# A change to a kernel

A Trainium2 kernel in Tile. Each change is traced through the code before it is run; then its result is given, and at the end why.

## The inputs

From the reference program:

~~~python
D_MODEL = 1024
BATCH = 1
SEQ = 2048
DEPTH = 2
N_MIXERS = 2
N_GLA = (DEPTH + 1) // N_MIXERS
N_RWKV = DEPTH // N_MIXERS
GLA_HEADS = 4
GLA_KEY_WIDTH = D_MODEL // 2
GLA_VAL_WIDTH = D_MODEL
GLA_DK = GLA_KEY_WIDTH // GLA_HEADS
GLA_DV = GLA_VAL_WIDTH // GLA_HEADS
GLA_GATE_RANK = 16
GLA_GATE_NORMALIZER = 16.0
GLA_CHUNK = 64
GLA_IN = 2 * GLA_KEY_WIDTH + 2 * GLA_VAL_WIDTH + GLA_GATE_RANK
RWKV_HEAD = 64
RWKV_WIDTH = D_MODEL
RWKV_HEADS = RWKV_WIDTH // RWKV_HEAD
RWKV_DECAY_RANK = 64
RWKV_ICLR_RANK = 64
RWKV_IN = 4 * RWKV_WIDTH + RWKV_DECAY_RANK + RWKV_ICLR_RANK
RMS_EPS = 1e-6
GN_EPS = 64e-5
kernel_name = "hybrid_gla_rwkv7_interleaved"
_first_inputs = setup_inputs
_narrow_inputs = setup_inputs
~~~

The reference program's inputs, by name, type and shape:

~~~text
x: float32 [1, 2048, 1024]
gla_pre_norm: float32 [1, 1024]
gla_w_in: float32 [1, 1024, 3088]
gla_w_alpha_up: float32 [1, 16, 512]
gla_b_alpha: float32 [1, 512]
gla_head_norm: float32 [1, 256]
gla_w_out: float32 [1, 1024, 1024]
gla_post_norm: float32 [1, 1024]
rwkv_pre_norm: float32 [1, 1024]
rwkv_w_in: float32 [1, 1024, 4224]
rwkv_mu: float32 [1, 4224]
rwkv_w0: float32 [1, 1024]
rwkv_w_decay_up: float32 [1, 64, 1024]
rwkv_a0: float32 [1, 1024]
rwkv_w_iclr_up: float32 [1, 64, 1024]
rwkv_k_k: float32 [1, 1024]
rwkv_k_a: float32 [1, 1024]
rwkv_r_k: float32 [1, 16, 64]
rwkv_ln_w: float32 [1, 1024]
rwkv_ln_b: float32 [1, 1024]
rwkv_w_out: float32 [1, 1024, 1024]
rwkv_post_norm: float32 [1, 1024]
~~~

## The kernel

This version passes the check below. Parts that the changes do not touch are left out, as marked.

~~~python
import math
from contextlib import ExitStack
import concourse.bass as bass
import concourse.tile as tile
from concourse import mybir
from concourse._compat import with_exitstack
F32 = mybir.dt.float32
F32R = mybir.dt.float32r
AF = mybir.ActivationFunctionType
ALU = mybir.AluOpType
PSUM = bass.MemoryType.PSUM
DRAM = bass.MemoryType.DRAM
P = 128
T = 2048
D = 1024
NK = D // P
HALF = 1024
NH = T // HALF
TB = 512
NTB = HALF // TB
C = 64
NC_ = TB // C
GH, GDK, GDV = 4, 128, 256
SC = 128
NS = TB // SC
NHP = 8
RMS_EPS = 1e-6
GN_EPS = 64e-5
KAPPA = math.exp(-0.5)
_INS = ["x", "gla_pre_norm", "gla_w_in", "gla_w_alpha_up", "gla_b_alpha", "gla_head_norm", "gla_w_out",
        "gla_post_norm", "rwkv_pre_norm", "rwkv_w_in", "rwkv_mu", "rwkv_w0", "rwkv_w_decay_up", "rwkv_a0",
        "rwkv_w_iclr_up", "rwkv_k_k", "rwkv_k_a", "rwkv_r_k", "rwkv_ln_w", "rwkv_ln_b", "rwkv_w_out",
        "rwkv_post_norm"]
_OUTS = [((1, T, D), "float32")]
class Trunk:
    def __init__(self, ctx, tc, ins, out):
        self.tc, self.nc, self.i, self.out = tc, tc.nc, ins, out
        self.sb = ctx.enter_context(tc.tile_pool(name="sb", bufs=1))
        self.pp = ctx.enter_context(tc.tile_pool(name="pp", bufs=1, space=PSUM))
        self.dr = ctx.enter_context(tc.tile_pool(name="dr", bufs=1, space=DRAM))
        self.n = 0
        self.last = {}
    BUFS = dict(R=4, ws=1, wh=2, wl=2, A=5, ra=3, ve=5, BK=5, bk=1, kx=3, rx=3, vx=2, sg=2, bv=2, ts=2, s=1, ce=1,
                a=1, kkx=1, sq=1, y=1, y2=1, AD=1, L=1, Tl=1, TD=1, TT=1, pp=1, wt=1, T=1, wa=1, up=2, st=4, cs=4, s1=8)
    PB = dict(pj=2, tp=2, x=1, ch=2, y=1)
    def t(self, tag, *shape, dt=F32):
        self.n += 1
        return self.sb.tile([P, *shape], dt, tag=tag, name=f"{tag}_{self.n}", bufs=self.BUFS[tag])
    def const(self, name, shape, dt=F32):
        return self.sb.tile(shape, dt, tag=name, name=name, bufs=1)
    def ps(self, tag, shape):
        self.n += 1
        return self.pp.tile(shape, F32, tag=tag, name=f"ps_{tag}_{self.n}", bufs=self.PB[tag])
    def mm(self, out, lhsT, rhs, start=True, stop=True):
        return self.nc.tensor.matmul(out, lhsT, rhs, start=start, stop=stop)
    def order(self, key, ins):
        prev = self.last.get(key)
        if prev is not None:
            self.tc.add_manual_dep(ins.ins, prev.ins.name,
                                   mybir.DependencyInfo(mybir.DependencyClass.NoSync, mybir.DependencyReason.DATA),
                                   reason="accumulation groups of one bank")
        self.last[key] = ins
    def mm3(self, out, lh, ll, rh, rl, nk, lsel, rsel, key=None, first=True, last=True):
        n = 3 * nk
        j = 0
        for k in range(nk):
            for a, b in ((lh, rh), (lh, rl), (ll, rh)):
                ins = self.mm(out, lsel(a, k), rsel(b, k), start=first and j == 0, stop=last and j == n - 1)
                if key is not None:
                    self.order(key, ins)
                j += 1
    def split(self, src, hi, lo):
        g = self.nc.gpsimd
        g.tensor_scalar(hi, src, 1.0, 0.0, op0=ALU.mult, op1=ALU.add)
        g.tensor_sub(lo, src, hi.bitcast(F32))
    def wblock(self, src, a, b):
        nc = self.nc
        w = a * b
        hi = self.t("wh", 1024, dt=F32R)
        lo = self.t("wl", 1024, dt=F32R)
        st = self.t("ws", 1024)[:, :w]
        nc.sync.dma_start(st.rearrange("p (k c) -> p k c", k=a), src.rearrange("(k p) c -> p k c", p=P))
        self.split(st, hi[:, :w], lo[:, :w])
        return (hi[:, :w].rearrange("p (k c) -> p k c", k=a), lo[:, :w].rearrange("p (k c) -> p k c", k=a))
    def setup(self):
        nc, i = self.nc, self.i
        g = nc.gpsimd
        nc.scalar.preload_act_table_set("natural_log_exp_and_others")
        ident = self.ident = self.const("ident", [P, P])
        g.memset(ident, 0.0)
        g.affine_select(out=ident, in_=ident, compare_op=ALU.not_equal, fill=1.0, base=0, pattern=[[-1, P]],
                        channel_multiplier=1)
        mk = self.mask = self.const("mask", [P, P])
        g.memset(mk, 1.0)
        for h in (0, 64):
            g.affine_select(out=mk[h:h + 64, 0:64], in_=mk[h:h + 64, 0:64], compare_op=ALU.is_gt, fill=0.0, base=0,
                            pattern=[[1, 64]], channel_multiplier=-1)
            g.affine_select(out=mk[h:h + 64, 64:128], in_=mk[h:h + 64, 64:128], compare_op=ALU.is_ge, fill=0.0,
                            base=0, pattern=[[1, 64]], channel_multiplier=-1)
        gm = self.gmask = self.t("AD", P)
# ... lines 101 to 117 left out
        X = mybir.AxisListType.X
# ... lines 119 to 128 left out
        rows = self.t("L", 1024)
# ... lines 130 to 157 left out
        self.x1 = [self.dr.tile([HALF, D], F32, tag=f"x1_{h}", name=f"x1_{h}", bufs=1) for h in range(NH)]
        self.h2 = [self.dr.tile([HALF, D], F32, tag=f"h2_{h}", name=f"h2_{h}", bufs=1) for h in range(NH)]
        self.ys = [[self.dr.tile([D, HALF], F32, tag=f"ys_{l}_{h}", name=f"ys_{l}_{h}", bufs=1) for h in range(NH)]
                   for l in range(2)]
    def rstd(self, ss, n):
        nc = self.nc
        w = ss.shape[1]
        u = self.t("s1", 8)
        nc.vector.tensor_scalar(u[:, 0:w], ss, 1.0 / n, RMS_EPS, op0=ALU.mult, op1=ALU.add)
        r = self.t("s1", 8)
        nc.gpsimd.tensor_tensor(r[:, 0:w], u[:, 0:w], self.nhalf.broadcast_to([P, w]), op=ALU.pow)
        return r[:, 0:w]
    def prenorm(self, src, gb, done):
        nc = self.nc
        hi = self.t("R", NK, TB, dt=F32R)
        lo = self.t("R", NK, TB, dt=F32R)
        done.append((hi, lo))
        n = 0
        for j in range(4):
            cols = slice(j * P, (j + 1) * P)
            xt = self.t(("bk", "L")[j % 2], D)
            nc.sync.dma_start(xt, src[cols, :])
            ss = self.t("s1", 8)
            nc.scalar.activation(lo[:, :, cols], xt.rearrange("p (k c) -> p k c", k=NK), AF.Square,
                                 accum_out=ss[:, 0:1])
            r = self.rstd(ss[:, 0:1], D)
            for kg in range(2):
                c2 = slice(kg * TB, (kg + 1) * TB)
                nc.vector.scalar_tensor_tensor(xt[:, c2], xt[:, c2], r, gb[kg], op0=ALU.mult, op1=ALU.mult)
            for kg in range(2):
                yield 0.2 + 0.1 * n
                tp = self.ps("tp", [P, 4, P])
                n += 1
# ... lines 191 to 195 left out
    def transposed(self, src, done):
        nc = self.nc
        n = 0
        for tb in range(NTB):
            hi = self.t("R", NK, TB, dt=F32R)
            lo = self.t("R", NK, TB, dt=F32R)
            for j in range(4):
                r0 = tb * TB + j * P
                xt = [self.t(t, TB) for t in ("kx", "rx")]
                for kg in range(2):
                    nc.sync.dma_start(xt[kg], src[r0:r0 + P, kg * TB:(kg + 1) * TB])
                for kg in range(2):
                    yield n / 16
                    n += 1
                    tp = self.ps("pj", [P, 4, P])
                    for k in range(4):
                        nc.tensor.transpose(tp[:, k, :], xt[kg][:, k * P:(k + 1) * P], self.ident)
                    o = hi[:, kg * 4:kg * 4 + 4, j * P:(j + 1) * P]
                    nc.scalar.copy(o, tp)
                    nc.vector.tensor_sub(lo[:, kg * 4:kg * 4 + 4, j * P:(j + 1) * P], tp, o.bitcast(F32))
            done.append((hi, lo))
    def outproj(self, ys, w, g, res, dst, g2=None, dst2=None):
        nc = self.nc
        gb = [self.t("ts", TB) for _ in range(2)]
        gb2 = [self.t("vx", TB) for _ in range(2)] if g2 is not None else None
        for v, t in ((g, gb), (g2, gb2)):
            for ch in range(2 if t else 0):
                nc.sync.dma_start(t[ch], v[0, ch * TB:(ch + 1) * TB].partition_broadcast(P))
        W = []
        for ch in range(2):
            rh = self.t("R", NK, TB, dt=F32R)
            rl = self.t("R", NK, TB, dt=F32R)
            for k in range(NK):
                st = self.t(("kx", "rx")[ch], TB)
                nc.sync.dma_start(st, w[k * P:(k + 1) * P, ch * TB:(ch + 1) * TB])
                nc.scalar.copy(rh[:, k, :], st)
                nc.vector.tensor_sub(rl[:, k, :], st, rh[:, k, :].bitcast(F32))
            W.append((rh, rl))
        c2 = lambda ch: slice(ch * TB, (ch + 1) * TB)
        for half in range(NH):
            for j in range(8):
                rows = slice(j * P, (j + 1) * P)
                lh, ll = self.wblock(ys[half][:, rows], NK, P)
                ss = self.t("s1", 8)
                py, o, xt = [], [], []
                for ch in range(2):
                    xt.append(self.t(("kx", "rx")[ch], TB))
                    nc.sync.dma_start(xt[ch], res[half][rows, c2(ch)])
                    py.append(self.ps(("pj", "tp")[ch], [P, TB]))
                    self.mm3(py[ch], lh, ll, *W[ch], NK, lambda a, k: a[:, k, :], lambda b, k: b[:, k, :])
                    o.append(self.t(("sq", "a")[ch], TB))
                    nc.scalar.activation(o[ch], py[ch], AF.Square, accum_out=ss[:, ch:ch + 1])
                nc.vector.tensor_add(ss[:, 2:3], ss[:, 0:1], ss[:, 1:2])
                r = self.rstd(ss[:, 2:3], D)
                for ch in range(2):
                    nc.vector.scalar_tensor_tensor(o[ch], py[ch], r, gb[ch], op0=ALU.mult, op1=ALU.mult)
                    nc.gpsimd.tensor_tensor(xt[ch], xt[ch], o[ch], op=ALU.add)
                    nc.sync.dma_start(dst[half][rows, c2(ch)], xt[ch])
                if g2 is None:
                    continue
                hs = [self.t(("kkx", "s")[ch], TB) for ch in range(2)]
                for ch in range(2):
                    nc.scalar.activation(hs[ch], xt[ch], AF.Square, accum_out=ss[:, 4 + ch:5 + ch])
                nc.vector.tensor_add(ss[:, 6:7], ss[:, 4:5], ss[:, 5:6])
                r = self.rstd(ss[:, 6:7], D)
                for ch in range(2):
                    nc.vector.scalar_tensor_tensor(hs[ch], xt[ch], r, gb2[ch], op0=ALU.mult, op1=ALU.mult)
                    nc.sync.dma_start(dst2[half][rows, c2(ch)], hs[ch])
    def sigmoid(self, o, src, bias=None):
        a = self.nc.scalar.activation
        if bias is None:
            a(o, src, AF.Exp, scale=-1.0)
        else:
            a(o, src, AF.Exp, scale=-1.0, bias=bias)
        a(o, o, AF.Ln, bias=self.one)
        a(o, o, AF.Exp, scale=-1.0)
    def gla(self):
        nc, i = self.nc, self.i
        w = i["gla_w_in"][0]
        gb = [self.t("bv", TB) for _ in range(2)]
        for kg in range(2):
            nc.sync.dma_start(gb[kg], i["gla_pre_norm"][0, kg * TB:(kg + 1) * TB].partition_broadcast(P))
        x = i["x"][0]
        hT = [[], []]
        pre = lambda half, tb: self.prenorm(x[half * HALF + tb * TB:half * HALF + (tb + 1) * TB, :], gb,
                                              hT[half])
        units = [(half, h, tbs) for half in range(NH)
                 for h, tbs in ((0, (0,)), (0, (1,)), (1, (0, 1)), (2, (0, 1)), (3, (0,)), (3, (1,)))]
        blocks, loaded = [], []
        for half, h, tbs in units:
            if h == 0:
                blocks.append((w[:, 3072:3088], NK, 16))
            o = (1024 + h * GDV, 1024 + h * GDV + P, h * P, 512 + h * P, 2048 + h * GDV, 2048 + h * GDV + P)
            blocks += [(w[:, c:c + P], NK, P) for c in o]
        def load():
            if blocks:
                loaded.append(self.wblock(*blocks.pop(0)))
        def take():
            load()
            return loaded.pop(0)
        load()
        self.merge(pre(0, 0))
        ads, prev = {}, []
        for u, (half, h, tbs) in enumerate(units):
            cur = []
            gens = [self.gla_rec(*p) for p in prev] + [self.gla_proj(u, half, h, tbs, hT[half], take, ads, cur)]
            if (h, tbs) == (0, (0,)):
                gens.append(pre(half, 1))
            if (h, tbs) == (3, (1,)) and half + 1 < NH:
                gens.append(pre(half + 1, 0))
            with self.tc.manual_schedule(engines={mybir.EngineType.PE}):
                self.merge(*gens)
            prev = [(half, h, tb, (k / len(tbs), 1 / len(tbs)), *c) for k, (tb, c) in enumerate(zip(tbs, cur))]
        self.merge(*(self.gla_rec(*p) for p in prev))
    def gla_proj(self, u, half, h, tbs, hT, take, ads, res):
# ... lines 311 to 313 left out
        def feat(pp, W, tb):
            nonlocal n
            for k in range(NK):
                yield n / tot
                n += 1
                for m, (a, b) in enumerate(((W[0], hT[tb][0]), (W[0], hT[tb][1]), (W[1], hT[tb][0]))):
                    self.mm(pp, a[:, k, :], b[:, k, :], start=k == 0 and m == 0, stop=k == NK - 1 and m == 2)
                if k == 2:
                    while late:
                        late.pop(0)()
        if h == 0:
            W = take()
            for tb in tbs:
                pa = self.ps("pj", [P, TB])
# ... lines 328 to 333 left out
        up = self.t("up", P)
# ... lines 335 to 366 left out
        for which in range(6):
            W = take()
            for tb, o in zip(tbs, res):
                pp = self.ps("pj", [P, NS, SC])
# ... lines 371 to 377 left out
                    def tokmajor(vT=vT, v=o[2][:, :, b * P:(b + 1) * P]):
                        pt = self.ps("tp", [P, NS, SC])
                        for m in range(NS):
                            nc.tensor.transpose(pt[:, m, :], vT[:, m, :], self.ident)
                        nc.vector.tensor_copy(v, pt)
# ... lines 383 to 397 left out
    def gla_rec(self, half, h, tb, span, q, k, v, sg, f):
        nc = self.nc
        at = lambda p: span[0] + span[1] * p
        Q = self.Q[h]
# ... lines 402 to 414 left out
        nc.vector.tensor_mul(att[64:128, :, 64:128], pa[64:128, :, 64:128],
                             self.gmask[64:128, 64:128].unsqueeze(1).broadcast_to([64, NS, 64]))
        Qb = self.t("y2", 2, GDV)
        Qf = self.t("y", 2, GDV)
        Qn = Qb[:, 1, :]
        nc.gpsimd.tensor_scalar(Qn, Q, f[:, 4:5], 0.0, op0=ALU.mult, op1=ALU.add)
        og = [self.t("BK", 2, GDV) for _ in range(2)]
        ss = self.t("s1", 8)
        po = None
        for n in range(NS):
            yield at(0.22 + 0.15 * n)
            if n % 2 == 0:
                po = self.ps(("y", "x")[n // 2], [P, 2, GDV])
            key = po.tensor.name
            pS = self.ps("ch", [P, GDV])
            self.mm(pS, kt[:, n, :], v[:, n, :])
            self.order(key, self.mm(po[:, n % 2, :], att[:, n, :], v[:, n, :], stop=False))
            self.order(key, self.mm(po[:, n % 2, :], q[:, n, :], Qn, start=False))
            nc.gpsimd.tensor_scalar(Qf[:, n % 2, :], Qn, f[:, n:n + 1], 0.0, op0=ALU.mult, op1=ALU.add)
            Qn = Q if n == NS - 1 else Qb[:, n % 2, :]
            nc.vector.scalar_tensor_tensor(Qn, pS, f[:, n:n + 1], Qf[:, n % 2, :], op0=ALU.mult, op1=ALU.add)
            if n % 2 == 1:
# ... lines 437 to 440 left out
                for m in range(2):
                    nc.vector.tensor_scalar(o[:, m, :], po[:, m, :], r[:, m:m + 1], None, op0=ALU.mult)
        for b in range(2):
            yield at(0.9 + 0.05 * b)
            pt = self.ps("tp", [P, NS, SC])
            for n in range(NS):
                nc.tensor.transpose(pt[:, n, :], og[n // 2][:, n % 2, b * P:(b + 1) * P], self.ident)
            oT = self.t(("sq", "BK")[b], TB)
            nc.vector.scalar_tensor_tensor(oT, pt.rearrange("p a b -> p (a b)"), self.v["gh"][:, b:b + 1], sg[b],
                                           op0=ALU.mult, op1=ALU.mult)
            r0 = h * GDV + b * P
            nc.sync.dma_start(self.ys[0][half][r0:r0 + P, tb * TB:(tb + 1) * TB], oT)
    def shifted(self, pp, blk, o):
        nc = self.nc
        ts = self.t("ts", 520)
        cr = self.carr[:, blk:blk + 1]
        nc.scalar.activation(ts[:, 1:TB + 1], pp, AF.Copy, scale=self.v["mu"][:, blk:blk + 1])
        nc.gpsimd.tensor_scalar(ts[:, 0:1], cr, 1.0, 0.0, op0=ALU.mult, op1=ALU.add)
        nc.gpsimd.tensor_scalar(cr, ts[:, TB:TB + 1], 1.0, 0.0, op0=ALU.mult, op1=ALU.add)
        nc.vector.scalar_tensor_tensor(o, pp, self.v["omu"][:, blk:blk + 1], ts[:, 0:TB], op0=ALU.mult, op1=ALU.add)
    def projw(self, hT, W, blk, outs):
        wh, wl = W
        for tb in range(NTB):
            pp = self.ps("pj", [P, TB])
            n = 0
            for k in range(NK):
                for a, b in ((wh, hT[tb][0]), (wh, hT[tb][1]), (wl, hT[tb][0])):
                    if n % 4 == 0:
                        yield (tb + n / 24) / NTB
                    self.mm(pp, a[:, k, :], b[:, k, :], start=n == 0, stop=n == 3 * NK - 1)
                    n += 1
            self.shifted(pp, blk, outs[tb])
    def rwkv(self):
        nc, i = self.nc, self.i
        w = i["rwkv_w_in"][0]
        N = NHP * NTB
        off = dict(kx=8, rx=0, vx=16, sg=24, wa=32)
        hT, up, tiles, built, loaded = [[], []], {}, {}, {}, []
        blocks, fills = [], {}
        for half in range(NH):
            first = half * (N + 2) - 2
            fills[first] = [("wa", half, 0), ("kx", half, 0)]
            fills[first + 1] = [("rx", half, 0), ("vx", half, 0)]
            for hp in range(NHP):
                n = first + 2 + NTB * hp
                nx = hp + 1 < NHP
                fills[n] = [("kx", half, hp + 1), ("rx", half, hp + 1)] * nx
                fills[n + 1] = [("sg", half, hp)] + [("vx", half, hp + 1)] * nx
            fills[first + N].append(fills[first + N + 1].pop(0))
        for n in sorted(fills):
            blocks += fills[n]
        def load():
            if blocks:
                b = blocks.pop(0)
                blk = off[b[0]] + b[2]
                loaded.append((b, blk, self.wblock(w[:, blk * P:(blk + 1) * P], NK, P)))
        def fill(n):
            cnt = len(fills.get(n, ()))
            for b in range(cnt):
                key, blk, W = loaded.pop(0)
                load()
                name, half, hp = key
                if name == "wa":
                    wa = self.t("wa", HALF)
                    o = [wa[:, tb * TB:(tb + 1) * TB] for tb in range(NTB)]
                else:
                    o = [self.t(name, TB) for _ in range(NTB)]
                tiles[key] = o
                for p in self.projw(hT[half], W, blk, o):
                    yield (b + p) / cnt
                if name == "wa":
                    for tb in range(NTB):
                        z = o[tb][0:64, :]
                        nc.scalar.activation(z, z, AF.Exp, scale=-2.0)
                        nc.vector.tensor_scalar(z, z, 1.0, None, op0=ALU.add)
                        nc.vector.reciprocal(z, z)
                        nc.vector.tensor_scalar(z, z, 2.0, -1.0, op0=ALU.mult, op1=ALU.add)
        def where(n):
            half, m = divmod(n, N + 2)
            return (half, *divmod(m, NTB)) if half < NH and m < N else None
        def load_up(hp):
            up[hp] = self.t("up", P)
            nc.sync.dma_start(up[hp][0:64, :], i["rwkv_w_decay_up"][0, :, hp * P:(hp + 1) * P])
            nc.sync.dma_start(up[hp][64:128, :], i["rwkv_w_iclr_up"][0, :, hp * P:(hp + 1) * P])
        def build(n):
            half, hp, tb = where(n)
            k, r, v = (tiles[t, half, hp][tb] for t in ("kx", "rx", "vx"))
            if tb == 0:
                load_up((hp + 1) % NHP)
            built[n] = yield from self.rbuild(hp, tb, tiles["wa", half, 0][tb], up[hp], k, r, v)
        def solve(n):
            ra, A, BK, ve, bv, pc, AD = built[n]
            yield from self.rsolve(ra, A, BK, AD)
        def rec(n):
            half, hp, tb = where(n)
            ra, A, BK, ve, bv, pc, AD = built.pop(n)
            yield from self.rrec(half, hp, tb, tiles["sg", half, hp][tb], ra, A, BK, ve, bv, pc)
        self.merge(self.transposed(self.h2[0], hT[0]))
        load()
        load_up(0)
        for n in range(-2, NH * (N + 2)):
            with self.tc.manual_schedule(engines={mybir.EngineType.PE}):
                self.merge(*([rec(n - 2)] if n > 1 and where(n - 2) else []),
                           *([solve(n - 1)] if n > 0 and where(n - 1) else []),
                           *([build(n)] if n >= 0 and where(n) else []), fill(n),
                           *([self.transposed(self.h2[1], hT[1])] if n == N - 1 else []))
    def merge(self, *gens):
        act = [[next(g, None), j, g] for j, g in enumerate(gens)]
        while True:
            act = [a for a in act if a[0] is not None]
            if not act:
                return
            a = min(act, key=lambda a: (a[0], a[1]))
            a[0] = next(a[2], None)
    def rbuild(self, hp, tb, wa, up, kx, rx, vx):
        nc = self.nc
        act, dve, pool = nc.scalar, nc.vector, nc.gpsimd
        col = lambda n: self.v[n][:, hp:hp + 1]
        V3 = lambda a: a.rearrange("p (c t) -> p c t", c=NC_)
        f1 = lambda a: a.rearrange("p c t -> p (c t)")
        yield 0.0
        pw = self.ps("tp", [P, TB])
        self.mm(pw, up[0:64, :], wa[0:64, :])
        s = self.t("s", NC_, C + 1)
        pool.memset(s[:, :, 0:1], 0.0)
        self.sigmoid(s[:, :, 1:C + 1], V3(pw), col("nw0"))
        ce = self.t("ce", NC_, C + 1)
        dve.tensor_tensor_scan(f1(ce), self.m520, f1(s), 0.0, op0=ALU.mult, op1=ALU.add)
        em = V3(f1(s)[:, 0:TB])
        act.activation(em, ce[:, :, 1:C + 1], AF.Exp, scale=KAPPA)
        ep = ce
        act.activation(f1(ep), f1(ce), AF.Exp, scale=-KAPPA)
        pc = self.t("cs", 8)
        pool.tensor_scalar(pc, ep[:, :, C], 1.0, 0.0, op0=ALU.mult, op1=ALU.add)
        pa = self.ps("tp", [P, TB])
        self.mm(pa, up[64:128, :], wa[64:128, :])
        a = self.t("a", TB)
        self.sigmoid(a, pa, col("na0"))
        kkx = self.t("kkx", TB)
        pool.tensor_scalar(kkx, kx, col("kk"), 0.0, op0=ALU.mult, op1=ALU.add)
        sq = self.t("sq", TB)
        act.activation(sq, kkx, AF.Square)
        yield 0.1
        pn = self.ps("tp", [P, TB])
        self.mm(pn, self.bo, sq)
        act.activation(sq, pn, AF.Ln, scale=2.0 ** 30)
        act.activation(sq, sq, AF.Exp, scale=-0.5, bias=self.c15)
        dve.scalar_tensor_tensor(kkx, sq, 1e12, kkx, op0=ALU.min, op1=ALU.mult)
        ra = self.t("ra", NC_, 2 * C)
        pool.tensor_tensor(ra[:, :, 0:C], V3(kkx), ep[:, :, 0:C], op=ALU.mult)
        ae = sq
        pool.tensor_tensor(ae, a, f1(em), op=ALU.mult)
        bk = self.t("bk", NC_, 3 * C)
        dve.scalar_tensor_tensor(bk[:, :, 0:C], V3(kkx), -1.0, V3(ae), op0=ALU.mult, op1=ALU.mult)
        act.copy(bk[64:128, :, 2 * C:], bk[64:128, :, 0:C])
        pool.tensor_scalar(a, a, col("ka"), col("oka"), op0=ALU.mult, op1=ALU.add)
        pool.tensor_tensor(kx, kx, a, op=ALU.mult)
        dve.tensor_mul(bk[:, :, C:2 * C], V3(kx), em)
        dve.tensor_mul(ra[:, :, C:], V3(rx), ep[:, :, 1:C + 1])
        yield 0.3
        dve.scalar_tensor_tensor(rx, rx, col("rk"), kx, op0=ALU.mult, op1=ALU.mult)
        H = (slice(0, 64), slice(64, 128))
        pv = self.ps("tp", [P, NC_, C])
        for c in range(NC_):
            if c % 4 == 0:
                yield 0.56 + c * 0.01
            for h in range(2):
                self.mm(pv[H[1 - h], c, :], vx[H[h], c * C:(c + 1) * C], self.cen[H[h], :])
        ve = []
# ... lines 610 to 614 left out
        A = [self.t("A", 4, 2, 2 * C) for _ in range(2)]
        lh = (bk[H[0], :, 0:2 * C], bk[H[1], :, C:3 * C])
# ... lines 617 to 627 left out
        BK = [self.t("BK", 4, 2, C) for _ in range(2)]
# ... lines 629 to 640 left out
        bv = self.t("bv", TB)
        dve.tensor_mul(bv, pb, vx)
        AD = self.t("AD", 32, NC_)
# ... lines 644 to 649 left out
    def rsolve(self, ra, A, BK, AD):
        nc = self.nc
        act, dve, pool = nc.scalar, nc.vector, nc.gpsimd
        H = (slice(0, 64), slice(64, 128))
        yield 0.0
        L = self.t("L", 32, 32)
        dve.transpose(L, AD.unsqueeze(2).broadcast_to([P, 32, 4, NC_]))
        Lr = L.rearrange("p t (m r) -> p t m r", r=4)
        Tl = self.t("Tl", 32, 8)
        dve.tensor_scalar(Tl, Lr[:, :, :, 0], self.m4[:, 0:1], None, op0=ALU.mult)
        for r in range(1, 4):
            dve.scalar_tensor_tensor(Tl, Lr[:, :, :, r], self.m4[:, r:r + 1], Tl, op0=ALU.mult, op1=ALU.add)
        for s in range(1, 31):
            n, w = 31 - s, (s + 3) // 4
            u = self.t("pp", 72)[:, 0:n * w].rearrange("p (t m) -> p t m", t=n)
            dve.tensor_mul(u, L[:, s + 1:32, s:s + 1].broadcast_to([P, n, w]),
                           Tl[:, s:s + 1, 0:w].broadcast_to([P, n, w]))
            dve.tensor_add(Tl[:, s + 1:32, 0:w], Tl[:, s + 1:32, 0:w], u)
        TD = self.t("TD", NC_, 32)
        dve.transpose(TD.rearrange("p c (m r) -> p m r c", r=4), Tl.rearrange("p t m -> p m t"))
        pool.tensor_tensor(TD, TD, self.id32.unsqueeze(1).broadcast_to([P, NC_, 32]), op=ALU.add)
        TT = self.t("TT", NC_, 32)
        dve.transpose(TT.rearrange("p c j -> p (c j)"), TD.rearrange("p c j -> p (c j)"))
        yield 0.70
        pW = self.ps("x", [P, NC_, 32])
        for c in range(NC_):
            for h in range(2):
                a0, a1 = slice(64 * h, 64 * h + 32), slice(64 * h + 32, 64 * h + 64)
                self.mm(pW[a1, c, :], A[c // 4][a0, c % 4, h, 32:64], TD[a0, c, :])
        Wt = self.t("wt", NC_, 32)
        for h in range(2):
            a1 = slice(64 * h + 32, 64 * h + 64)
            act.copy(Wt[a1], pW[a1])
        Ti = self.t("T", NC_, C)
        pool.tensor_scalar(Ti[:, :, 0:32], TD, self.m01[:, 0:1], 0.0, op0=ALU.mult, op1=ALU.add)
        pool.tensor_scalar(Ti[:, :, 32:64], TD, self.m01[:, 1:2], 0.0, op0=ALU.mult, op1=ALU.add)
        yield 0.76
        pT = self.ps("x", [P, NC_, 32])
        for c in range(NC_):
            for h in range(2):
                a1 = slice(64 * h + 32, 64 * h + 64)
                self.mm(pT[a1, c, :], TT[a1, c, :], Wt[a1, c, :])
        for h in range(2):
            a1 = slice(64 * h + 32, 64 * h + 64)
            act.copy(Ti[a1, :, 0:32], pT[a1])
        for h in range(2):
            for cg in range(2):
                pool.tensor_scalar(A[cg][H[h], :, h, 0:C], ra[H[h], cg * 4:cg * 4 + 4, 0:C], 1.0, 0.0, op0=ALU.mult,
                                   op1=ALU.add)
        for cg in range(2):
            yield 0.83 + 0.07 * cg
            pX = self.ps("x", [P, 4, 2, C])
            for cc in range(4):
                c = cg * 4 + cc
                for h in range(2):
                    self.mm(pX[H[h], cc, 0, :], Ti[H[h], c, :], BK[cg][H[h], cc, h, :])
                    self.mm(pX[H[h], cc, 1, :], Ti[H[h], c, :], A[cg][H[h], cc, h, C:])
            for h in range(2):
                act.copy(BK[cg][H[h], :, h, :], pX[H[h], :, 0, :])
                act.copy(A[cg][H[h], :, h, C:], pX[H[h], :, 1, :])
    def rrec(self, half, hp, tb, g, ra, A, BK, ve, bv, pc):
        nc = self.nc
        act, dve, pool = nc.scalar, nc.vector, nc.gpsimd
        H = (slice(0, 64), slice(64, 128))
        col = lambda n: self.v[n][:, hp:hp + 1]
        yield 0.0
        S = self.S[:, hp, :]
        act.copy(ve[0][H[0], 0, 0, :], S[H[0]])
        act.copy(ve[0][H[1], 0, 1, :], S[H[1]])
        py = self.ps("y", [P, NC_, C])
        key = py.tensor.name
        for c in range(NC_):
            p_c = pc[:, c:c + 1]
            cg, cc = c // 4, c % 4
            yield 0.03 + c * 0.11
            pe = self.ps("ch", [P, C])
            for h in range(2):
                self.mm(pe[H[h]], A[cg][:, cc, h, 0:C], ve[cg][:, cc, h, :])
            act.copy(ve[cg][H[0], cc, 0, :], pe[H[0]])
            act.copy(ve[cg][H[1], cc, 1, :], pe[H[1]])
            yield 0.08 + c * 0.11
            pS = self.ps("ch", [P, C])
            for h in range(2):
                self.mm(pS[H[h]], BK[cg][:, cc, h, :], ve[cg][:, cc, h, :])
            sp = self.t("st", C)
            pool.tensor_scalar(sp, S, p_c, 0.0, op0=ALU.mult, op1=ALU.add)
            for h in range(2):
                self.order((key, h), self.mm(py[H[h], c, :], S[H[h]], ra[H[h], c, C:], stop=False))
                self.order((key, h), self.mm(py[H[h], c, :], ve[cg][:, cc, h, :], A[cg][:, cc, h, C:],
                                                  start=False))
            if c < NC_ - 1:
                for h in range(2):
                    dve.scalar_tensor_tensor(ve[(c + 1) // 4][H[h], (c + 1) % 4, h, :], pS[H[h]], p_c[H[h]], sp[H[h]], op0=ALU.mult,
                                             op1=ALU.add)
                Sn = self.t("st", C)
            else:
                Sn = self.S[:, hp, :]
            dve.scalar_tensor_tensor(Sn, pS, p_c, sp, op0=ALU.mult, op1=ALU.add)
            S = Sn
        y = self.t("y", TB)
        pyf = py.rearrange("p c t -> p (c t)")
        act.copy(y, pyf)
        y2 = self.t("y2", TB)
        act.activation(y2, pyf, AF.Square)
        yield 0.95
        pn = self.ps("ch", [P, TB])
        self.mm(pn, self.bo, y2)
        act.activation(y2, pn, AF.Ln, scale=1.0 / C, bias=self.geps)
        act.activation(y2, y2, AF.Exp, scale=-0.5)
        pool.tensor_tensor(y, y, y2, op=ALU.mult)
        dve.scalar_tensor_tensor(y, y, col("lw"), bv, op0=ALU.mult, op1=ALU.add)
        self.sigmoid(y2, g)
        pool.tensor_tensor(g, g, y2, op=ALU.mult)
        dve.scalar_tensor_tensor(y, y, col("lb"), g, op0=ALU.add, op1=ALU.mult)
        nc.sync.dma_start(self.ys[1][half][hp * P:(hp + 1) * P, tb * TB:(tb + 1) * TB], y)
@with_exitstack
def trunk_kernel(ctx: ExitStack, tc: tile.TileContext, ins: dict, out: bass.AP):
    k = Trunk(ctx, tc, ins, out)
    k.setup()
    rows = lambda a, h: a[0, h * HALF:(h + 1) * HALF, :]
    k.gla()
    both = lambda a: [rows(a, h) for h in range(NH)]
    k.outproj(k.ys[0], ins["gla_w_out"][0], ins["gla_post_norm"], both(ins["x"]), k.x1, ins["rwkv_pre_norm"], k.h2)
    k.rwkv()
    k.outproj(k.ys[1], ins["rwkv_w_out"][0], ins["rwkv_post_norm"], k.x1, both(out))
def kernel(**inputs):
    import numpy as _np
    import concourse.bacc as _bacc
    from concourse.bass_utils import run_bass_kernel_spmd as _run
    nc = _bacc.Bacc("TRN2", target_bir_lowering=False, num_devices=1)
    arrays, args = {}, {}
    for name in _INS:
        a = _np.ascontiguousarray(inputs[name])
        arrays[f"in_{name}_dram"] = a
        args[name] = nc.dram_tensor(f"in_{name}_dram", a.shape, mybir.dt.from_np(a.dtype), kind="ExternalInput").ap()
    shape, dtype = _OUTS[0]
    out = nc.dram_tensor("out_0_dram", shape, mybir.dt.from_np(_np.dtype(dtype)), kind="ExternalOutput").ap()
    with tile.TileContext(nc, schedule_with_timeline_sim=True) as tc:
        trunk_kernel(tc, args, out)
    r = _run(nc, [arrays], core_ids=[0])
    return r.results[0]["out_0_dram"]
~~~

## The check

Each version is built for the chip and then run in the instruction-level simulator with its race detector on. The run must end, and the outputs must be finite and agree with the reference within bounds. A version can fail by a data race, a semaphore race, a deadlock, NaN or inf, wrong values, a read of memory that it has not written, or a refusal by the build. The simulator fills memory that was never written with NaN and refuses most reads of bytes that still belong to an earlier tile. Tile gives a tile its slot at its first write; tiles of one tag take their slots in the order in which the code first writes them, while other ready work may be reordered; a deadlock over slots is found when the kernel is built.

## Change 1, to the kernel above

~~~diff
--- before.py
+++ after.py
@@ -232,17 +232,27 @@
                 nc.vector.tensor_sub(rl[:, k, :], st, rh[:, k, :].bitcast(F32))
             W.append((rh, rl))
         c2 = lambda ch: slice(ch * TB, (ch + 1) * TB)
+        nxt = None
         for half in range(NH):
             for j in range(8):
                 rows = slice(j * P, (j + 1) * P)
-                lh, ll = self.wblock(ys[half][:, rows], NK, P)
+                if nxt is None:
+                    nxt = self.wblock(ys[half][:, rows], NK, P)
+                lh, ll = nxt
+                nxt = None
+                if j < 7:
+                    nxt = self.wblock(ys[half][:, (j + 1) * P:(j + 2) * P], NK, P)
                 ss = self.t("s1", 8)
                 py, o, xt = [], [], []
                 for ch in range(2):
                     xt.append(self.t(("kx", "rx")[ch], TB))
                     nc.sync.dma_start(xt[ch], res[half][rows, c2(ch)])
                     py.append(self.ps(("pj", "tp")[ch], [P, TB]))
-                    self.mm3(py[ch], lh, ll, *W[ch], NK, lambda a, k: a[:, k, :], lambda b, k: b[:, k, :])
+                    for k in range(NK):
+                        if k % 2 == 0:
+                            yield
+                        for m, (a, b) in enumerate(((lh, W[ch][0]), (lh, W[ch][1]), (ll, W[ch][0]))):
+                            self.mm(py[ch], a[:, k, :], b[:, k, :], start=k == 0 and m == 0, stop=k == NK - 1 and m == 2)
                     o.append(self.t(("sq", "a")[ch], TB))
                     nc.scalar.activation(o[ch], py[ch], AF.Square, accum_out=ss[:, ch:ch + 1])
                 nc.vector.tensor_add(ss[:, 2:3], ss[:, 0:1], ss[:, 1:2])
@@ -465,59 +475,60 @@
             n = 0
             for k in range(NK):
                 for a, b in ((wh, hT[tb][0]), (wh, hT[tb][1]), (wl, hT[tb][0])):
-                    if n % 4 == 0:
-                        yield (tb + n / 24) / NTB
+                    if n % 6 == 0:
+                        yield
                     self.mm(pp, a[:, k, :], b[:, k, :], start=n == 0, stop=n == 3 * NK - 1)
                     n += 1
             self.shifted(pp, blk, outs[tb])
-    def rwkv(self):
+    def rwkv(self, out):
         nc, i = self.nc, self.i
         w = i["rwkv_w_in"][0]
         N = NHP * NTB
         off = dict(kx=8, rx=0, vx=16, sg=24, wa=32)
         hT, up, tiles, built, loaded = [[], []], {}, {}, {}, []
-        blocks, fills = [], {}
+        blocks = []
         for half in range(NH):
-            first = half * (N + 2) - 2
-            fills[first] = [("wa", half, 0), ("kx", half, 0)]
-            fills[first + 1] = [("rx", half, 0), ("vx", half, 0)]
+            blocks += [(n, half, 0) for n in ("wa", "kx", "rx", "vx")]
             for hp in range(NHP):
-                n = first + 2 + NTB * hp
                 nx = hp + 1 < NHP
-                fills[n] = [("kx", half, hp + 1), ("rx", half, hp + 1)] * nx
-                fills[n + 1] = [("sg", half, hp)] + [("vx", half, hp + 1)] * nx
-            fills[first + N].append(fills[first + N + 1].pop(0))
-        for n in sorted(fills):
-            blocks += fills[n]
+                blocks += [("kx", half, hp + 1), ("rx", half, hp + 1)] * nx + [("sg", half, hp)]
+                blocks += [("vx", half, hp + 1)] * nx
         def load():
             if blocks:
                 b = blocks.pop(0)
                 blk = off[b[0]] + b[2]
                 loaded.append((b, blk, self.wblock(w[:, blk * P:(blk + 1) * P], NK, P)))
-        def fill(n):
-            cnt = len(fills.get(n, ()))
-            for b in range(cnt):
-                key, blk, W = loaded.pop(0)
-                load()
-                name, half, hp = key
-                if name == "wa":
-                    wa = self.t("wa", HALF)
-                    o = [wa[:, tb * TB:(tb + 1) * TB] for tb in range(NTB)]
-                else:
-                    o = [self.t(name, TB) for _ in range(NTB)]
-                tiles[key] = o
-                for p in self.projw(hT[half], W, blk, o):
-                    yield (b + p) / cnt
-                if name == "wa":
-                    for tb in range(NTB):
-                        z = o[tb][0:64, :]
-                        nc.scalar.activation(z, z, AF.Exp, scale=-2.0)
-                        nc.vector.tensor_scalar(z, z, 1.0, None, op0=ALU.add)
-                        nc.vector.reciprocal(z, z)
-                        nc.vector.tensor_scalar(z, z, 2.0, -1.0, op0=ALU.mult, op1=ALU.add)
+        def stream():
+            load()
+            for half in range(NH):
+                yield from self.transposed(self.h2[half], hT[half])
+                for _ in range(4 + 4 * NHP - 3):
+                    key, blk, W = loaded.pop(0)
+                    load()
+                    name, _, hp = key
+                    if name == "wa":
+                        wa = self.t("wa", HALF)
+                        o = [wa[:, tb * TB:(tb + 1) * TB] for tb in range(NTB)]
+                    else:
+                        o = [self.t(name, TB) for _ in range(NTB)]
+                    tiles[key] = o
+                    yield from self.projw(hT[half], W, blk, o)
+                    if name == "wa":
+                        for tb in range(NTB):
+                            z = o[tb][0:64, :]
+                            nc.scalar.activation(z, z, AF.Exp, scale=-2.0)
+                            nc.vector.tensor_scalar(z, z, 1.0, None, op0=ALU.add)
+                            nc.vector.reciprocal(z, z)
+                            nc.vector.tensor_scalar(z, z, 2.0, -1.0, op0=ALU.mult, op1=ALU.add)
+            yield from out
+        filler = stream()
+        def fill(cnt):
+            for c in range(cnt):
+                yield c / cnt
+                next(filler, None)
         def where(n):
-            half, m = divmod(n, N + 2)
-            return (half, *divmod(m, NTB)) if half < NH and m < N else None
+            half, m = divmod(n, N + 1)
+            return (half, *divmod(m, NTB)) if 0 <= half < NH and m < N else None
         def load_up(hp):
             up[hp] = self.t("up", P)
             nc.sync.dma_start(up[hp][0:64, :], i["rwkv_w_decay_up"][0, :, hp * P:(hp + 1) * P])
@@ -533,24 +544,32 @@
             yield from self.rsolve(ra, A, BK, AD)
         def rec(n):
             half, hp, tb = where(n)
-            ra, A, BK, ve, bv, pc, AD = built.pop(n)
-            yield from self.rrec(half, hp, tb, tiles["sg", half, hp][tb], ra, A, BK, ve, bv, pc)
-        self.merge(self.transposed(self.h2[0], hT[0]))
-        load()
+            ra, A, BK, ve, bv, pc, AD = built[n]
+            built[n] = yield from self.rrec(hp, ra, A, BK, ve, pc)
+            built[n] += (bv,)
+        def post(n):
+            half, hp, tb = where(n)
+            yield from self.rpost(half, hp, tb, tiles["sg", half, hp][tb], *built.pop(n))
         load_up(0)
-        for n in range(-2, NH * (N + 2)):
+        for _ in range(16 + 4 * 8 + 1):
+            next(filler)
+        last = NH * (N + 1)
+        some = {N - 2: 8, N - 1: 24, N: 24, last - 3: 8, last - 2: 16, last - 1: 24, last: 28, last + 1: 8}
+        for n in range(last + 2):
+            cnt = some.get(n, 16)
             with self.tc.manual_schedule(engines={mybir.EngineType.PE}):
-                self.merge(*([rec(n - 2)] if n > 1 and where(n - 2) else []),
-                           *([solve(n - 1)] if n > 0 and where(n - 1) else []),
-                           *([build(n)] if n >= 0 and where(n) else []), fill(n),
-                           *([self.transposed(self.h2[1], hT[1])] if n == N - 1 else []))
+                self.merge(*(g(n - d) for d, g in ((3, post), (2, rec), (1, solve), (0, build)) if where(n - d)),
+                           fill(cnt))
+        for _ in filler:
+            pass
+    SLOTS = 16
     def merge(self, *gens):
         act = [[next(g, None), j, g] for j, g in enumerate(gens)]
         while True:
             act = [a for a in act if a[0] is not None]
             if not act:
                 return
-            a = min(act, key=lambda a: (a[0], a[1]))
+            a = min(act, key=lambda a: (int(a[0] * self.SLOTS + 1e-6), a[1]))
             a[0] = next(a[2], None)
     def rbuild(self, hp, tb, wa, up, kx, rx, vx):
         nc = self.nc
@@ -707,7 +726,7 @@
             for h in range(2):
                 act.copy(BK[cg][H[h], :, h, :], pX[H[h], :, 0, :])
                 act.copy(A[cg][H[h], :, h, C:], pX[H[h], :, 1, :])
-    def rrec(self, half, hp, tb, g, ra, A, BK, ve, bv, pc):
+    def rrec(self, hp, ra, A, BK, ve, pc):
         nc = self.nc
         act, dve, pool = nc.scalar, nc.vector, nc.gpsimd
         H = (slice(0, 64), slice(64, 128))
@@ -721,13 +740,13 @@
         for c in range(NC_):
             p_c = pc[:, c:c + 1]
             cg, cc = c // 4, c % 4
-            yield 0.03 + c * 0.11
+            yield c / 8
             pe = self.ps("ch", [P, C])
             for h in range(2):
                 self.mm(pe[H[h]], A[cg][:, cc, h, 0:C], ve[cg][:, cc, h, :])
             act.copy(ve[cg][H[0], cc, 0, :], pe[H[0]])
             act.copy(ve[cg][H[1], cc, 1, :], pe[H[1]])
-            yield 0.08 + c * 0.11
+            yield (c + 0.5) / 8
             pS = self.ps("ch", [P, C])
             for h in range(2):
                 self.mm(pS[H[h]], BK[cg][:, cc, h, :], ve[cg][:, cc, h, :])
@@ -751,7 +770,12 @@
         act.copy(y, pyf)
         y2 = self.t("y2", TB)
         act.activation(y2, pyf, AF.Square)
-        yield 0.95
+        return y, y2
+    def rpost(self, half, hp, tb, g, y, y2, bv):
+        nc = self.nc
+        act, dve, pool = nc.scalar, nc.vector, nc.gpsimd
+        col = lambda n: self.v[n][:, hp:hp + 1]
+        yield 0.07
         pn = self.ps("ch", [P, TB])
         self.mm(pn, self.bo, y2)
         act.activation(y2, pn, AF.Ln, scale=1.0 / C, bias=self.geps)
@@ -769,9 +793,10 @@
     rows = lambda a, h: a[0, h * HALF:(h + 1) * HALF, :]
     k.gla()
     both = lambda a: [rows(a, h) for h in range(NH)]
-    k.outproj(k.ys[0], ins["gla_w_out"][0], ins["gla_post_norm"], both(ins["x"]), k.x1, ins["rwkv_pre_norm"], k.h2)
-    k.rwkv()
-    k.outproj(k.ys[1], ins["rwkv_w_out"][0], ins["rwkv_post_norm"], k.x1, both(out))
+    for _ in k.outproj(k.ys[0], ins["gla_w_out"][0], ins["gla_post_norm"], both(ins["x"]), k.x1, ins["rwkv_pre_norm"],
+                       k.h2):
+        pass
+    k.rwkv(k.outproj(k.ys[1], ins["rwkv_w_out"][0], ins["rwkv_post_norm"], k.x1, both(out)))
 def kernel(**inputs):
     import numpy as _np
     import concourse.bacc as _bacc
~~~

### Trace

1. The hunks, in order.
- `outproj`: becomes a generator. It loads the next `wblock` one `j` ahead (tags `wh`, `wl`, `ws`), yields every second `k`, and issues its matmuls straight into `pj`/`tp`.
- `projw`: yields every 6 matmuls, without a value.
- `rwkv(out)`: `fills` is replaced by one generator `stream` (transposes, projections, then `out`), advanced by `fill(cnt)`. `where` uses period N+1. A `post` stage runs at distance 3.
- `merge`: compares `int(a[0]*16+1e-6)`, then the argument index.
- `rrec`: ends after `y`, `y2` and returns them. `rpost` takes the rest: `ch`, `y`, `y2`, `g` (tag `sg`), `bv`, and the DMA to `ys[1]`.
- `trunk_kernel`: runs the first `outproj` dry and passes the second to `rwkv`. The diff does not touch `BUFS` or `PB`.

2. Yield counts. `transposed` gives 2·4·2 = 16. One block gives 2 tb · 24/6 = 8. Blocks per half: 4 + 7·3 + 8 = 33, equal to `4 + 4 * NHP - 3`. One half is 16 + 264 = 280 yields. The prelude takes 16+32+1 = 49, so wa, kx0, rx0 and vx0 are complete and the stream stands at the first yield of kx1. Rounds 0..13 take 16 each (kx, rx on even rounds; sg, vx on odd). Round 14 takes 8 (sg7). Rounds 15 and 16 take 48, which is 16 transposes and four blocks. Total 329 = 280+49, so half 1 starts aligned at n=17.

3. Are the tiles of a build present? `build(2hp)` needs kx, rx from round 2hp-2 and vx from 2hp-1. Each round ends one yield into the next block, so the last `shifted` has been issued. `where(-3)` gives half -1 and is refused by `0 <= half`. The names hold.

4. Does `out` read `ys[1]` before it is written? After round 31 the count is 561, so `out` stands at its yield 1. Rounds 32, 33, 34 and 35 bring it to 17, 41, 69 and 77. Half 0 was posted by n=18. Half 1, j=0 and j=1 (columns 0:256) are loaded on the way to yield 65, in round 34 at c=23, merge slot 13. The last tb=0 post (m=14) is issued in round 34, slot 1, before that. Columns 512 and up are loaded after round 35, which holds post m=15. Every read follows its write.

5. Does `R` (4 buffers) fit? hT of half 0 uses four, half 1 takes them after the 33 blocks of half 0 in the stream, and `out`'s W takes them after half 1's blocks. The one-ahead `wblock` holds two of `wh`/`wl`, which have two each; the third is issued after the first one's matmuls. These fit.

6. How long do `bv` and `sg` now live? `bv` is written at the end of `build(m)` in round m and read in `rpost` by `dve.scalar_tensor_tensor(y, y, col("lw"), bv, ...)`, now in round m+3; before it was read in `rec`, round m+2. `sg` is read by `rpost` too. `BUFS` keeps `bv=2`, `sg=2`, `vx=2`, so a first write waits for a release that comes a round later.

7. Round 2: `bv(2)` needs the slot of `bv(0)`, freed by `post(0)` in round 3. `dve.tensor_mul(bv, pb, vx)` waits, keeping vx of m=2 and `pb`. The tag of `pb` is in a left-out line. By itself this is a delay: if `pb` sits in one of two `tp` slots, the other still turns over, and in round 3 `post(0)` comes in merge slot 1.

8. Round 3, by hand. `build(3)` ends with `bv(3)`, which needs `bv(1)`, freed by `post(1)` in round 4. So vx of m=3 (hp 1, tb 1) stays held until then. The fill issues sg1 and then vx2:
- sg1 tb0 takes the slot of sg0 tb0, freed by `post(0)` in this round.
- sg1 tb1 needs sg0 tb1, read by `post(1)`, round 4. Its `shifted` vector instruction waits, and it is the last reader of its `pj` tile: one of two `pj` slots is held.
- vx2 tb0 needs vx1 tb0, freed once `bv(2)` is written after `post(0)`. It goes through.
- vx2 tb1 needs vx1 tb1, still read by the waiting `bv(3)` multiply. Its `shifted` waits and keeps the second `pj` slot.

So at the end of round 3 both `pj` slots (`pj=2`) wait, directly or through `bv`, on `post(1)`.

9. Which comes first on TensorE in round 4, `post(1)` or another `pj` write? `rpost` yields 0.07 before its matmul: int(1.12) = slot 1. `fill(16)` yields 0/16, slot 0, then 1/16, slot 1. In slot 0 the fill is resumed once and calls `next(filler)`, which issues six matmuls of kx3 tb0 into a new `pj` tile. Then slot 1 is reached, where `post` has the lowest index. So the kx3 matmuls precede `self.mm(pn, self.bo, y2)`.

10. Does something let `pn` go ahead? The rounds stand in `self.tc.manual_schedule(engines={mybir.EngineType.PE})`, whose name and use say that TensorE keeps code order. In code order the kx3 matmul waits for a `pj` slot, both wait for `post(1)`, and `post(1)` needs `pn`, queued behind that matmul.

11. Could `sg` or `bv` be released without `pn`? `bv` is read with `y` after `y *= y2`, where y2 is computed from `pn`. `self.sigmoid(y2, g)` writes y2 after that, and the release of `g` follows the last `scalar_tensor_tensor`. Both hang on `pn`. Other vector work being reordered does not help, since the missing matmul is on TensorE.

12. Was the cycle absent before? `rec(1)` read sg0 tb1 and `bv(1)` in round 3 at 0.95, and its `pn` was issued in that round. The passing order had sg1 in the earlier part of round 3 and vx2 in the later, the final `shifted` coming near the end, so the second `pj` slot was not yet stuck at `pn`. Moving the readers one round on, behind a fill step, is what closes the ring.

13. Remaining places. `y` and `y2` (one buffer each) are written at the end of `rec(m)` and read by `post(m)` early next round, before the next writer. The `rpost` operands are SBUF for pool; `pn` is read by ACT only. No new operand is illegal.

14. Weighing. No unwritten read and no wrong value shows. The slot ring of steps 8 to 10 is met in round 4 whenever TensorE follows code order, and it is found when the kernel is built. The remaining doubt is the exact behaviour of `manual_schedule`. The forecast is a deadlock over the slots of `sg`, `bv`, `vx` and `pj`.

Verdict before the run: it deadlocks (chance of passing: 17 in 100).

### Result

The version deadlocked.

~~~text
DeadlockException: Deadlock detected!
Tile up_2029_10817 (needed by I-10818, InstDMACopy from kernel.py::534) is waiting for a slot of tag 'up' of pool 'sb' (bufs=2); all of that tag's slots are held by up_1548_8367, up_1788_9586.
Tile s_1946_10315 (needed by I-10316, InstMemset from kernel.py::584) is waiting for a slot of tag 's' of pool 'sb' (bufs=1); all of that tag's slots are held by s_1826_9701.
Tile kkx_1951_10332 (needed by I-10333, InstTensorScalarPtr from kernel.py::599) is waiting for a slot of tag 'kkx' of pool 'sb' (bufs=1); all of that tag's slots are held by kkx_1831_9718.
Tile sg_1666_8967 (needed by I-9259, InstTensorScalarPtr from kernel.py::470) is waiting for a slot of tag 'sg' of pool 'sb' (bufs=2); all of that tag's slots are held by sg_1461_7908, sg_1665_8966.
Tile bv_1779_9552 (needed by I-9553, InstTensorTensor from kernel.py::661) is waiting for a slot of tag 'bv' of pool 'sb' (bufs=2); all of that tag's slots are held by bv_1539_8333, bv_1659_8938.
Tile vx_1739_9267 (needed by I-9573, InstTensorScalarPtr from kernel.py::470) is waiting for a slot of tag 'vx' of pool 'sb' (bufs=2); all of that tag's slots are held by vx_1516_8121, vx_1738_9266.
Tile ps_pj_1787_9582 (needed by I-9722, InstMatmult from kernel.py::55) is waiting for a slot of tag 'pj' of pool 'pp' (bufs=2); all of that tag's slots are held by ps_pj_1724_9192, ps_pj_1761_9399.
Tile ts_1844_9804 (needed by I-9806, InstTensorScalarPtr from kernel.py::468) is waiting for a slot of tag 'ts' of pool 'sb' (bufs=2); all of that tag's slots are held by ts_1734_9255, ts_1781_9569.
Tile ws_1905_10193 (needed by I-10194, InstDMACopy from kernel.py::82) is waiting for a slot of tag 'ws' of pool 'sb' (bufs=1); all of that tag's slots are held by ws_1858_9879.
Tile wh_1856_9877 (needed by I-9881, InstTensorScalarPtr from kernel.py::74) is waiting for a slot of tag 'wh' of pool 'sb' (bufs=2); all of that tag's slots are held by wh_1735_9260, wh_1782_9574.
[cut]
~~~

## Trying a fix

Steps 8 to 10 found it: `ps_pj_1724` and `ps_pj_1761` await `sg_1666` and `vx_1739`, the latter through `bv_1779`, while `ps_pj_1787` precedes `pn`. `post` must therefore lead its round. The early last `sg` block would likewise pin `ts`, needed by `out`, in round 32.

~~~diff
--- before.py
+++ after.py
@@ -555,5 +555,5 @@
             next(filler)
         last = NH * (N + 1)
-        some = {N - 2: 8, N - 1: 24, N: 24, last - 3: 8, last - 2: 16, last - 1: 24, last: 28, last + 1: 8}
+        some = {N - 2: 8, N - 1: 24, N: 24, last - 3: 0, last - 2: 8, last - 1: 24, last: 28, last + 1: 8}
         for n in range(last + 2):
             cnt = some.get(n, 16)
@@ -776,5 +776,5 @@
         act, dve, pool = nc.scalar, nc.vector, nc.gpsimd
         col = lambda n: self.v[n][:, hp:hp + 1]
-        yield 0.07
+        yield 0.0
         pn = self.ps("ch", [P, TB])
         self.mm(pn, self.bo, y2)
~~~

`post` now issues `pn` before any fill in its round, so the waiting `sg`, `bv` and `vx` writes can finish. The last `sg` block moves to round 32 and `out` multiplies from round 33, once `post` can free its `ts`; half 1 of `ys[1]` is read after round 35. No buffer is added. The risk is a further ring through `tp` or `x` in left-out lines; a pass is likelier than not. Chance of passing: 70 in 100.

The patched version passed the check.

The run shows that the ring is gone and that the outputs pass; the patched version was not run on a chip. For the check the patch cures the fault: `pn` now precedes every fill step of its round. It gives up the fill step that ran ahead of `pn`, all fill in round 31, and `out`'s matmuls in round 32. Holding `fill`'s first step back to slot 1 was another place. The `some` hunk was not tested alone, so its need is unproven.

## Why change 1 failed

Where TensorE keeps code order, a matmul that waits for a slot must not stand ahead of the matmul whose result frees that slot. The rule comes from `manual_schedule` on PE together with slots granted at first write. The old kernel was protected because `rrec` read `bv` and `g` a round earlier, and issued `pn` in that round, ahead of the next round's `pj` tiles.

On a chip. The build stops while the instructions are being ordered, so no program exists and nothing reaches a chip.

The trace in hindsight. The forecast was right. Steps 8 and 9 decided it, and the held and waiting tiles in the message match them. Step 10 rested on a guess about `manual_schedule` and slots; both the deadlock and the pass of the patched version fit it. Step 7 rested on a left-out line for the tag of `pb`, and the printed part of the message, which is cut, does not name `tp`. The trace does not mention `ts`, both of whose slots are also held in the message; step 5 checks `out` for `R`, `wh` and `wl` alone.

To carry over. When a change moves the last reader of a tile to a later pipeline round while its tag keeps its `bufs`, find which PSUM tiles the delayed writers keep, and check whether the fixed PE order asks for another such tile before the matmul that would free them.
